# A change to a kernel

A Trainium2 kernel in raw Bass. Each change is traced through the code before it is run; then its result is given, and at the end why.

## The inputs

From the reference program:

~~~python
D_MODEL = 1024
BATCH = 1
SEQ = 256
DEPTH = 1
CHUNK = 64
SWA_HEADS = 16
SWA_KV_HEADS = 4
SWA_HEAD_DIM = 64
SWA_WINDOW = 128
SWA_WIN_CHUNKS = SWA_WINDOW // CHUNK
GDN_HEADS = 8
GDN_DK = 128
GDN_DV = 128
CONV_K = 4
N_GROUPS = 4
EXPERTS_PER_GROUP = 8
N_EXPERTS = N_GROUPS * EXPERTS_PER_GROUP
TOP_K = 2
D_EXPERT = 256
PLE_DIM = 256
LN_EPS = 1e-5
NORM_EPS = 1e-6
NEG_INF = -1e30
DN_ALPHA = (2 * DEPTH) ** 0.25
DN_BETA = (8 * DEPTH) ** -0.25
A_Q = SWA_HEADS * SWA_HEAD_DIM
A_KV = SWA_KV_HEADS * SWA_HEAD_DIM
B_QK = GDN_HEADS * GDN_DK
B_V = GDN_HEADS * GDN_DV
B_QKV = 2 * B_QK + B_V
SPLIT_SIZES = (A_Q, A_KV, A_KV, B_QKV, B_V, GDN_HEADS, GDN_HEADS, D_MODEL, D_MODEL)
IN_WIDTH = sum(SPLIT_SIZES)
kernel_name = 'hybrid_swa_sink_gdn_hmoe_deepnorm_block'
~~~

The reference program's inputs, by name, type and shape:

~~~text
x: float32 [1, 256, 1024]
p: float32 [1, 1, 256, 256]
w_in: float32 [1, 1024, 7696]
attn_sink: float32 [1, 16]
conv_w: float32 [1, 4, 3072]
a_log: float32 [1, 8]
dt_bias: float32 [1, 8]
gdn_norm_g: float32 [1, 128]
w_branch_a: float32 [1, 1024, 1024]
w_branch_b: float32 [1, 1024, 1024]
w_out: float32 [1, 1024, 1024]
ln1_g: float32 [1, 1024]
ln1_b: float32 [1, 1024]
w_route_group: float32 [1, 1024, 4]
b_route_group: float32 [1, 4]
w_route_expert: float32 [1, 1024, 32]
b_route_expert: float32 [1, 32]
w_exp_gate: float32 [1, 32, 1024, 256]
w_exp_up: float32 [1, 32, 1024, 256]
w_exp_down: float32 [1, 32, 256, 1024]
w_ple_gate: float32 [1, 1024, 1024]
b_ple_gate: float32 [1, 1024]
w_ple_proj: float32 [1, 256, 1024]
ln2_g: float32 [1, 1024]
ln2_b: float32 [1, 1024]
~~~

## The kernel

This version passes the check below. Parts that the changes do not touch are left out, as marked.

~~~python
import math
from contextlib import ExitStack
import concourse.bass as bass
from concourse import mybir
from concourse.alu_op_type import AluOpType as ALU
F32 = mybir.dt.float32
F32R = mybir.dt.float32r
I32 = mybir.dt.int32
U32 = mybir.dt.uint32
ACT = mybir.ActivationFunctionType
AX_X = mybir.AxisListType.X
P = 128
KB = 1024
D = 1024
T = 256
TT = T // P
KT = D // P
# ... lines 18 to 23 left out
TAPS = 4
U = H * TT
N_EXP = 32
N_GRP = 4
# ... lines 28 to 32 left out
ALPHA = 2.0 ** 0.25
LN_EPS = 1e-5
# ... lines 35 to 48 stand in the diff
    b += [("kva", "x", KT, KA, W)]
    b += [("z", "x", KT, ZB + W * i, W) for i in range(2)]
    b += [("ga", "x", KT, GA + W * i, W) for i in range(2)]
    b += [("gb", "x", KT, GB + W * i, W) for i in range(2)]
# ... lines 53 to 57 left out
    b += [("pg", "h", KT, W * i, W) for i in range(2)]
    return b
def build(nc, x, p, w_in, attn_sink, conv_w, a_log, dt_bias, gdn_norm_g, w_branch_a, w_branch_b, w_out,
          ln1_g, ln1_b, w_route_group, b_route_group, w_route_expert, b_route_expert,
# ... lines 62 to 78 stand in the diff
    with ctx:
        BASE = 17 * KB
# ... lines 81 to 91 left out
        before = perm("before", [P, P])
# ... lines 93 to 100 left out
        ab = perm("ab", [P, TT, 16])
# ... lines 102 to 122 left out
        rt_b = perm("rt_b", [P, N_GRP + N_EXP])
        iota_e = perm("iota_e", [P, N_EXP])
        iota_s = perm("iota_s", [P, SLOTS])
        lg = perm("lg", [P, TT, N_GRP + N_EXP])
# ... lines 127 to 141 left out
        STREAM = (cursor[0] + 127) // 128 * 128
        raw = at("raw", [P, RAWS, CHUNK, W], F32, STREAM)
        w_hi = at("w_hi", [P, RING, W], F32R, STREAM + 32 * KB)
        w_lo = at("w_lo", [P, RING, W], F32R, STREAM + 48 * KB)
# ... lines 146 to 149 left out
        def pair(name, off, kt=KT):
# ... lines 151 to 160 left out
        x_tok = area("x_tok", [P, TT, D], 92)
# ... lines 162 to 173 left out
        conv_in = area("conv_in", [P, 2, 4, TAPS - 1 + T], 60)
# ... lines 175 to 225 left out
        def block_bank(b):
            o = (len(blocks) - b) % 2 * 1024
            return dbank[:, o:o + 1024]
        def sem(name):
            return ctx.enter_context(nc.semaphore(name))
# ... lines 231 to 237 stand in the diff
        def wait(eng, s, v):
            if not isinstance(v, int) or v > 0:
# ... lines 240 to 242 left out
            def link(ins):
                n[0] += 1
                ins.then_inc(s, 1)
                return ins
            def settle():
                if n[0]:
                    eng.wait_ge(s, n[0])
            return link, settle
        kv_b = names.index("kva")
        last = {n: len(names) - 1 - names[::-1].index(n) for n in set(names)}
# ... lines 253 to 261 stand in the diff
        conv_ready, conv_th, conv_out = sem("conv_ready"), sem("conv_tanh"), sem("conv_out")
        squared, sq_summed, rs_ready, normed = sem("squared"), sem("sq_summed"), sem("rs_ready"), sem("normed")
# ... lines 264 to 308 left out
        def dtb_rows():
            return dtb[:].unsqueeze(1).to_broadcast([P, TT, H])
        def neg_rows():
            return neg_a[:].unsqueeze(1).to_broadcast([P, TT, H])
        def win_slices(b, k0, n):
# ... lines 314 to 336 stand in the diff
                for j, src in enumerate((w_exp_gate, w_exp_up)):
                    sp.dma_start(w_gu[s_][:, :, j, :],
                                 src[0, e].rearrange("o (k p) n -> p (o k) n", p=P)).then_inc(gu_load[s_], 16)
            def load_dn(s_, e):
                sp.dma_start(w_dn[s_][:], w_exp_down[0, e].rearrange("o (k p) n -> p (o k) n", p=P)
# ... lines 342 to 348 stand in the diff
                    sp.dma_start(x_again[:], x[0].rearrange("(t q) d -> q t d", q=P)).then_inc(x2_loaded, 16)
                if b == last["wa"]:
                    sp.wait_ge(ya_made, NC)
                    sp.dma_start(ln1g[:], ln1_g[0:1].to_broadcast([P, D])).then_inc(ln1_loaded, 16)
                    sp.dma_start(ln1b[:], ln1_b[0:1].to_broadcast([P, D])).then_inc(ln1_loaded, 16)
                    sp.dma_start(p_tok[:], p[0, 0].rearrange("(t q) d -> q t d", q=P)).then_inc(p_loaded, 16)
                if b == last["wo"]:
                    sp.wait_ge(block_read, last["wa"] + 1)
                    sp.dma_start(pleb[:], b_ple_gate[0:1].to_broadcast([P, D])).then_inc(pleb_loaded, 16)
                    sp.wait_ge(block_done, last["wa"] + 1)
# ... lines 359 to 371 stand in the diff
            sp.wait_ge(block_read, last["pp"] + 1)
            sp.dma_start(ln2g[:], ln2_g[0:1].to_broadcast([P, D])).then_inc(ln2_loaded, 16)
            sp.dma_start(ln2b[:], ln2_b[0:1].to_broadcast([P, D])).then_inc(ln2_loaded, 16)
            sp.wait_ge(lo_ready, len(slices))
            load_gu(3, bass.ds(3, 1))
            def quad_loads(r, i):
                for par in range(2):
                    for s_ in (2 * par, 2 * par + 1):
                        sp.wait_ge(gu_done, 32 * r + 4 * i + s_ - 3)
                        load_gu(s_, bass.ds(4 * i + s_, 1))
                    sp.wait_ge(dn_done, 32 * r + 4 * i + 2 * par - 2)
# ... lines 383 to 386 left out
            sp.wait_ge(rt_done, 1)
# ... lines 388 to 392 left out
            for t in range(TT):
                sp.wait_ge(h_ready, TT + t + 1)
                sp.dma_start(out[0, t * P:(t + 1) * P, :], h_tok[:, t, :]).then_inc(stored, 16)
            sp.wait_ge(stored, 16 * TT)
        @block.tensor
        def _(pe):
            mm, tr = nc.tensor.matmul, nc.tensor.transpose
            at_slice = [0]
            def slices_pe(n):
                for _ in range(n):
                    j = at_slice[0]
                    at_slice[0] += 1
                    b, kt = slices[j]
                    name, act_pair, kts, _, wd = blocks[b]
                    a_hi, a_lo = pairs[act_pair]
                    if kt == 0:
                        if b >= 2:
                            pe.wait_ge(block_read, b - 1)
                        if act_pair == "ya":
                            pe.wait_ge(ya_made, NC)
                        elif act_pair == "p":
                            pe.wait_ge(p_made, 1)
                    if act_pair in lo_before and blocks[b - 1][1] != act_pair and kt % 2 == 0:
                        pe.wait_ge(lo_made, lo_before[act_pair] + kt // 2 + 1)
                    pe.wait_ge(lo_ready, j + 1)
# ... lines 418 to 423 stand in the diff
                    elif name == "kva":
                        outs = [(cols[:, c * T:(c + 1) * T], c * P, None) for c in range(2)]
                        outs += [(cols[:, 512 + t * 256:768 + t * 256], 256, t) for t in range(TT)]
                    else:
                        outs = [(cols[:, t * 512:t * 512 + wd], 0, t) for t in range(TT)]
                    seen = set()
                    for o, c0, t in outs:
                        bank = c0 // 256 if t is None else ("b" if name == "kva" else t)
# ... lines 432 to 438 stand in the diff
                                ins = mm(o, a[:, kt, t * P:(t + 1) * P], w_[:, c0:wd], start=begin, stop=end,
                                         skip_group_check=True)
                    if kt == kts - 1:
                        ins.then_inc(block_done, 1)
                        pe.wait_ge(block_done, b + 1)
                        pe.nop().then_inc(slice_used, 1)
                    else:
                        ins.then_inc(slice_used, 1)
            def turn_tokens(src, banks=range(4), tile_ready=None):
                def turn(q, k, t):
                    return tr(xbank[:, q * 512 + k * T + t * P:q * 512 + k * T + (t + 1) * P],
                              src[:, t, (2 * q + k) * P:(2 * q + k + 1) * P], ident[:])
                if tile_ready:
                    pe.wait_ge(tile_ready, 1)
                    for q in banks:
                        for k in range(2):
                            turn(q, k, 0)
                    pe.wait_ge(tile_ready, TT)
                for q in banks:
                    for k in range(2):
                        for t in range(1 if tile_ready else 0, TT):
# ... lines 460 to 471 stand in the diff
            for t in range(TT):
                mm(xbank[:, t * H:(t + 1) * H], tri[:], decay_g[:, t, :], start=True, stop=True)
# ... lines 474 to 478 left out
            def norm_sums(n):
# ... lines 480 to 483 left out
                    pe.wait_ge(rs_ready, n - 1)
                for hh in range(2):
# ... lines 486 to 492 stand in the diff
            slices_pe(8)
            norm_sums(2)
            slices_pe(8)
# ... lines 496 to 528 left out
            pe.wait_ge(conv_out, 6)
# ... lines 530 to 556 left out
            def scan_a(n):
                t, b = n // 2, n % 2
                rows = slice(b * C, (b + 1) * C)
                tok = slice(n * C, (n + 1) * C)
# ... lines 561 to 603 left out
            def att_scores(c):
                if c == 0:
                    pe.wait_ge(block_read, kv_b + 1)
# ... lines 607 to 665 left out
            slices_pe(wo_mid - at_slice[0])
            pe.wait_ge(p_made, 1)
            pe.wait_ge(merged_ready, 2)
            turn_tokens(merged, range(2, 4))
# ... lines 670 to 677 stand in the diff
            mm(xbank[:, N_EXP:2 * N_EXP], ones[:], picked[:, 0, :], start=True, stop=False, skip_group_check=True)
            mm(xbank[:, N_EXP:2 * N_EXP], before[:], picked[:, 1, :], start=False, stop=True, skip_group_check=True)
            mm(xbank[:, 2 * N_EXP:3 * N_EXP], ones[:], picked[:, 0, :], start=True, stop=False, skip_group_check=True)
# ... lines 681 to 684 left out
            pe.wait_ge(block_read, len(blocks) - 1)
# ... lines 686 to 704 left out
            def scatter(m, par, hf):
                pe.wait_ge(ylo_ready, 2 * m + hf + 1)
# ... lines 707 to 754 left out
            def expert_pass(r):
# ... lines 756 to 759 left out
                if isinstance(r, int):
                    pe.wait_ge(block_read, len(blocks))
# ... lines 762 to 777 left out
        def _(act):
# ... lines 779 to 781 left out
            for dst, src in ((alog, a_log), (dtb, dt_bias)):
                act.dma_start(dst[:], src[0:1].to_broadcast([P, H])).then_inc(small_loaded, 16)
            act.dma_start(norm_g[:], gdn_norm_g[0:1].to_broadcast([P, P])).then_inc(small_loaded, 16)
            act.dma_start(conv_rows[0:TAPS * 24, :], conv_w[0].rearrange("k (c q) -> (k c) q", q=P)
                          ).then_inc(small_loaded, 16)
            act.dma_start(sink_all[:], attn_sink[0:1].to_broadcast([P, 2 * HP])).then_inc(small_loaded, 16)
            act.dma_start(rt_b[:, 0:N_GRP], b_route_group[0:1].to_broadcast([P, N_GRP])).then_inc(bias_loaded, 16)
# ... lines 789 to 795 stand in the diff
                if reader[name] == "scalar":
# ... lines 797 to 808 stand in the diff
                    for hs in range(2):
                        for hh in range(2):
# ... lines 811 to 816 left out
                    act.nop().then_inc(block_read, 1)
                elif name == "z":
                    if n == 0:
                        act.wait_ge(conv_out, 6)
                    fn(zg[:, :, n * W:(n + 1) * W], tok, ACT.Tanh, scale=0.5).then_inc(z_th, 1)
                elif name == "pp":
                    fn(acc[:, :, n * W:(n + 1) * W], tok, ACT.Copy, scale=0.5).then_inc(block_read, 1)
                elif name in ("ga", "gb"):
# ... lines 825 to 828 left out
                    fn((th_a if name == "ga" else th_b)[:, :, n * W:(n + 1) * W], tok, ACT.Tanh,
                       scale=0.5).then_inc(block_read, 1)
# ... lines 831 to 840 stand in the diff
            def slices_act(n):
                for _ in range(n):
                    j = at_slice[0]
# ... lines 844 to 855 stand in the diff
                        finish(end_slice[j - LEAD - 4])
            def pair_hi(name, n, banks=range(4)):
                hi = pairs[name][0]
                for q in banks:
# ... lines 860 to 867 stand in the diff
            act.wait_ge(small_loaded, 16 * 5)
            by_half = sink_all[:].rearrange("p (q two) -> p two q", two=2)
            for hh in range(2):
# ... lines 871 to 884 stand in the diff
            def norm_rs(n):
                act.wait_ge(sq_summed, n + 1)
                if n >= 2:
                    act.wait_ge(normed, n - 1)
                src = xbank[:, (n % 2) * 1024:(n % 2) * 1024 + 1024].rearrange("p (c t) -> p c t", c=4)
# ... lines 890 to 896 stand in the diff
            slices_act(8)
            norm_rs(2)
            slices_act(8)
# ... lines 900 to 913 left out
            for lev in range(1, 6):
                act.wait_ge(lev_prod, lev)
                fn(prod[:], xbank[:, 0:1024].rearrange("p (u c) -> p u c", u=U), ACT.Copy).then_inc(lev_copied, 1)
                slices_act(4)
            for n in range(NC):
# ... lines 919 to 922 left out
                fn(v_new[rows, :], xbank[rows, 0:1024], ACT.Copy).then_inc(vn_ready, 1)
                slices_act(1)
                act.wait_ge(o_done, n + 1)
                fn(o_tok[rows, t, :], xbank[rows, 1024:2048], ACT.Copy).then_inc(o_read, 1)
                slices_act(1)
            for c in range(NC):
# ... lines 929 to 934 left out
                fn(prT[0:kk], xbank[0:kk, 1024:2048].rearrange("p (c t) -> p c t", c=HP), ACT.Copy).then_inc(pt_read, 1)
                slices_act(ATT_SLICES[c][1])
                act.wait_ge(pv_done, c + 1)
                fn(pairs["ya"][0][:, :, c * C:(c + 1) * C], xbank[:, 0:512].rearrange("p (c t) -> p c t", c=HP),
                   ACT.Copy).then_inc(ya_hi, 1)
# ... lines 940 to 950 left out
            fn(pairs["p"][0][:], psX[:, 3, :].rearrange("p (k t) -> p k t", k=2), ACT.Copy).then_inc(p_hi, 1)
# ... lines 952 to 963 left out
            slices_act(pp_mid + LEAD - at_slice[0])
            pair_hi("h", 3)
# ... lines 966 to 972 stand in the diff
            slices_act(4)
            slices_act(len(slices) + LEAD - at_slice[0])
            finish(len(blocks) - 1)
            def take_gather(step, buf, part, a):
                act.wait_ge(gather_done, step + 1)
                k0 = 4 * part + 2 * a
                fn(gath[:, buf, k0:k0 + 2, :], psD[:, a, :].rearrange("p (k s) -> p k s", k=2),
                   ACT.Copy).then_inc(gath_ready, 1)
# ... lines 981 to 986 left out
            def expert_pass(r):
# ... lines 988 to 991 left out
                with act.Fori(0, N_EXP // 8) as i:
                    for q in range(4):
# ... lines 994 to 1004 left out
                        for hf in range(2):
                            act.wait_ge(dn_done, 2 * n + hf + 1)
# ... lines 1007 to 1016 left out
        def _(dve):
            v = nc.vector
            link, settle = chain(dve, vec)
# ... lines 1020 to 1038 stand in the diff
                            wt = conv_c[:, tap, ct0 + c:ct0 + c + 1]
                            src = xin[:, c, tap:tap + T]
# ... lines 1041 to 1048 left out
                    ins.then_inc(conv_ready, 1)
                elif name == "z":
                    dve.wait_ge(z_th, n + 1)
                    v.scalar_tensor_tensor(zg[:, :, c0:c0 + W], zg[:, :, c0:c0 + W], 1.0, tok, ALU.add, ALU.mult
                                           ).then_inc(block_read, 1)
                elif name == "wb":
                    dve.wait_ge(block_done, b + 1)
                    dve.wait_ge(block_read, last["gb"] + 1)
                    v.scalar_tensor_tensor(merged[:, :, c0:c0 + W], th_b[:, :, c0:c0 + W], 1.0, tok, ALU.add, ALU.mult
                                           ).then_inc(block_read, 1)
                elif name == "wa":
                    dve.wait_ge(block_done, b + 1)
# ... lines 1061 to 1064 left out
                    v.engine_nop().then_inc(block_read, 1)
# ... lines 1066 to 1069 left out
                elif name == "wo":
                    dve.wait_ge(block_done, b + 1)
                    dve.wait_ge(ax_ready, 1)
                    for t in range(TT):
# ... lines 1074 to 1076 left out
                        link(v.bn_stats(stats[:, t, n, :], h_tok[:, t, c0:c0 + W]))
                    v.engine_nop().then_inc(block_read, 1)
# ... lines 1079 to 1089 stand in the diff
                    for t in range(TT):
                        ins = v.tensor_tensor(th_p[:, t, c0:c0 + W], tok[:, t, :], pleb[:, c0:c0 + W], ALU.add)
                    ins.then_inc(block_read, 1)
                    dve.wait_ge(block_read, b + 1)
# ... lines 1094 to 1103 stand in the diff
                    dve.wait_ge(pg_th, n + 1)
                    cs = slice(n * W, (n + 1) * W)
                    link(v.scalar_tensor_tensor(acc[:, :, cs], th_p[:, :, cs], 1.0, acc[:, :, cs], ALU.add, ALU.mult))
# ... lines 1107 to 1112 left out
            def slices_dve(n):
                for _ in range(n):
# ... lines 1115 to 1125 stand in the diff
                        finish(end_slice[j - LEAD - 4])
            def pair_lo(name, n, banks=range(4)):
                hi, lo = pairs[name]
                for q in banks:
# ... lines 1130 to 1139 stand in the diff
            v.scalar_tensor_tensor(softb[:], soft[:], -1.0, soft[:], ALU.mult, ALU.max).then_inc(ab1, 1)
            dve.wait_ge(ab2, 1)
            link(v.scalar_tensor_tensor(soft[:], soft[:], 0.0, softb[:], ALU.max, ALU.add))
            link(v.tensor_scalar(beta[:], beta[:], 1.0, None, ALU.add))
            settle()
            v.scalar_tensor_tensor(decay_g[:], soft[:], -1.0, neg_rows(), ALU.mult, ALU.mult).then_inc(ab3, 1)
# ... lines 1146 to 1152 stand in the diff
            settle()
            v.tensor_tensor(to_end[:], xbank[:, 16:32].rearrange("p (t h) -> p t h", t=TT), gc[:], ALU.subtract
                            ).then_inc(cum_read, 1)
            def normalise(n):
                dst = (kT if n < 2 else qT)[:, 4 * (n % 2):4 * (n % 2) + 4, :]
# ... lines 1158 to 1164 stand in the diff
            slices_dve(8)
            normalise(2)
            slices_dve(8)
# ... lines 1168 to 1193 left out
            v.tensor_tensor(inv[:], eye_u, inv[:], ALU.subtract).then_inc(inv_ready, 1)
            link(v.tensor_tensor(invT[:], LT[:], level_mask[:, 0:1, :].to_broadcast([P, U, C]), ALU.mult))
            settle()
            v.tensor_tensor(invT[:], eye_u, invT[:], ALU.subtract).then_inc(inv_ready, 1)
# ... lines 1198 to 1201 left out
            for t in range(TT):
                dve.wait_ge(vtr, t + 1)
                v.tensor_tensor(vb[:, t, :].rearrange("p (h c) -> p h c", h=H),
                                xbank[:, t * D:(t + 1) * D].rearrange("p (h c) -> p h c", h=H),
                                beta_half[:, t, :].unsqueeze(2).to_broadcast([P, H, P]), ALU.mult).then_inc(vb_ready, 1)
            slices_dve(2)
            dve.wait_ge(cum_exp, 1)
            for t in range(TT):
                dve.wait_ge(ktr, t + 1)
                v.tensor_tensor(kdec[:, t, :].rearrange("p (h c) -> p h c", h=H),
                                xbank[:, t * D:(t + 1) * D].rearrange("p (h c) -> p h c", h=H),
                                to_end[:, t, :].unsqueeze(2).to_broadcast([P, H, P]), ALU.mult).then_inc(kdec_ready, 1)
            slices_dve(2)
            for lev in range(1, 6):
                slices_dve(2)
                if lev < 5:
                    dve.wait_ge(lev_join, 2 * lev - 1)
                    v.tensor_tensor(inv[:], inv[:], uv(2), ALU.subtract).then_inc(inv_ready, 1)
                dve.wait_ge(lev_join, min(2 * lev, 9))
                v.tensor_tensor(invT[:], invT[:], uv(0), ALU.subtract).then_inc(inv_ready, 1)
                slices_dve(2)
            for n in range(NC):
                t, b = n // 2, n % 2
                rows = slice(b * C, (b + 1) * C)
                if n > 0:
                    dve.wait_ge(ks_done, 2 * n - 1)
                    v.tensor_tensor(R[rows, :], vb[rows, t, :], xbank[rows, 0:1024], ALU.subtract).then_inc(r_ready, 1)
                slices_dve(2)
                if n < NC - 1:
# ... lines 1231 to 1234 left out
                    else:
                        dve.wait_ge(s_scaled, n)
                        v.tensor_tensor(S[:], S[:], src, ALU.add).then_inc(s_ready, 1)
                slices_dve(1)
            for c in range(NC):
# ... lines 1240 to 1270 left out
                hi, lo = pairs["ya"]
                v.tensor_tensor(lo[:, :, c * C:(c + 1) * C], xbank[:, 0:512].rearrange("p (c t) -> p c t", c=HP),
                                hi[:, :, c * C:(c + 1) * C].bitcast(F32), ALU.subtract).then_inc(ya_made, 1)
# ... lines 1274 to 1287 left out
            v.tensor_tensor(pairs["p"][1][:], psX[:, 3, :].rearrange("p (k t) -> p k t", k=2),
                            pairs["p"][0][:].bitcast(F32), ALU.subtract).then_inc(p_made, 1)
# ... lines 1290 to 1306 left out
            dve.wait_ge(ln1_loaded, 32)
            layer_norm(0, h_tok, ln1g, ln1b, h_ready)
# ... lines 1309 to 1315 stand in the diff
            settle()
            for t in range(TT):
# ... lines 1318 to 1341 left out
            v.tensor_tensor(r_small[:, 0, :], top8[:, :, 1, 1], top8[:, :, 1, 0], ALU.subtract).then_inc(rt_in, 1)
# ... lines 1343 to 1347 left out
            v.tensor_tensor(picked[:], hot[:, 0], hot[:, 1], ALU.add).then_inc(rt_picked, 1)
# ... lines 1349 to 1359 left out
                link(v.tensor_scalar(hot[:, 1, t, :], hot[:, 1, t, :], r_small[:, 5, t:t + 1], None, ALU.mult))
            settle()
# ... lines 1362 to 1368 stand in the diff
            link(v.scalar_tensor_tensor(posm[:, :, 0:N_EXP], pos, 1.0, picked[:], ALU.add, ALU.mult))
            link(v.tensor_reduce(n_max[:], xbank[:, 2 * N_EXP:3 * N_EXP], AX_X, ALU.max))
# ... lines 1371 to 1389 left out
            def expert_pass(r):
                if not isinstance(r, int):
# ... lines 1392 to 1395 left out
                    v.tensor_scalar(posm[:], posm[:], -float(SLOTS), None, ALU.add).then_inc(pass_shift, 1)
# ... lines 1397 to 1402 left out
                def add_outputs(m, hf):
                    cs = slice(hf * W, (hf + 1) * W)
                    for t in range(TT):
                        dve.wait_ge(sc_out, 4 * m + 2 * hf + t + 1)
                        dve.wait_ge(acc_added, 4 * m + 1)
                        v.tensor_tensor(acc[:, t, cs], acc[:, t, cs], psX[:, t, :], ALU.add).then_inc(acc_added, 1)
                def expert_pair(i, q, first=False):
# ... lines 1410 to 1426 left out
                    for hf in range(2):
                        dve.wait_ge(yhi_ready, 2 * n + hf + 1)
                        cs = slice(hf * W, (hf + 1) * W)
# ... lines 1430 to 1453 left out
        def _(pool):
            g_ = nc.gpsimd
            count_up, settle = chain(pool, pool_s)
            def link(ins):
                count_up(ins)
                settle()
# ... lines 1460 to 1513 left out
            pool.wait_ge(small_loaded, 16 * 5)
            g_.tensor_scalar(norm_g[:], norm_g[:], 0.5, None, ALU.mult).then_inc(z_free, 1)
            for n in range(4):
                pool.wait_ge(conv_out, n + 1)
# ... lines 1518 to 1523 left out
            g_.tensor_tensor(dec_up[:], d4(mask_upper[:]), dec_sub[:], ALU.subtract).then_inc(dec_masked, 1)
# ... lines 1525 to 1560 left out
def kernel(**inputs):
# ... lines 1562 to 1567 left out
    for name in _INS:
        a = _np.ascontiguousarray(inputs[name])
        arrays[f"in_{name}_dram"] = a
        args.append(nc.dram_tensor(f"in_{name}_dram", a.shape, _mybir.dt.from_np(a.dtype), kind="ExternalInput").ap())
    for i, (shape, dtype) in enumerate(_OUTS):
        dt = _mybir.dt.from_np(_np.dtype(dtype))
        args.append(nc.dram_tensor(f"out_{i}_dram", shape, dt, kind="ExternalOutput").ap())
# ... lines 1575 to 1577 left out
~~~

## The check

Each version is built for the chip and then run in the instruction-level simulator with its race detector on. The run must end, and the outputs must be finite and agree with the reference within bounds. A version can fail by a data race, a semaphore race, a deadlock, NaN or inf, wrong values, a read of memory that it has not written, or a refusal by the build. The simulator fills memory that was never written with NaN and refuses most reads of bytes that still belong to an earlier tile. The race detector takes semaphore waits and drains, with what follows from them, as order. Queue order serves between TensorE's matmuls and transposes, except in the row-tile case below; on another engine it does not order a compute instruction's write after an earlier compute instruction's read, whatever the distance. It also counts as data races, when nothing orders them, two engines on one PSUM bank and 32-partition quadrant, reads included; two matmuls from different row tiles of one tiling mode into one bank and quadrant; and two Pool instructions in which different Q7 cores both read or both write the same 16 partitions, the cores being counted from each operand's start partition. A wait on an engine's compute instruction covers its earlier compute instructions. Most reads of SBUF or PSUM bytes last written under another tensor's name are refused, padding included.

## Change 1, to the kernel above

~~~diff
--- before.py
+++ after.py
@@ -35,14 +35,14 @@
 NORM_EPS = 1e-6
 BIG = 1e30
 W = 512
+NARROW = ("ab", "rt")
 QA, KA, VA, QB, KB_, VB, ZB, BETA, GA, GB = 0, 1024, 1280, 1536, 2560, 3584, 4608, 5632, 5648, 6672
 LEAD = 5
 RING = 8
 CHUNK = 4
 RAWS = 4
 def plan_blocks():
-    b = [("ab", "x", KT, BETA, 16)]
-    b += [("k", "x", KT, KB_ + W * i, W) for i in range(2)]
+    b = [("k", "x", KT, KB_, W), ("ab", "x", KT, BETA, 16), ("k", "x", KT, KB_ + W, W)]
     b += [("q", "x", KT, QB + W * i, W) for i in range(2)]
     b += [("v", "x", KT, VB + W * i, W) for i in range(2)]
     b += [("qa", "x", KT, QA + W * i, W) for i in range(2)]
@@ -62,17 +62,26 @@
           w_exp_gate, w_exp_up, w_exp_down, w_ple_gate, b_ple_gate, w_ple_proj, ln2_g, ln2_b, out):
     blocks = plan_blocks()
     names = [b[0] for b in blocks]
-    slices = [(b, kt) for b, blk in enumerate(blocks) for kt in range(blk[2])]
-    first_slice = [next(j for j, s in enumerate(slices) if s[0] == b) for b in range(len(blocks))]
+    slices = []
+    for b, blk in enumerate(blocks):
+        if blk[0] in NARROW:
+            for kt in range(KT):
+                slices += [(b, kt)] + ([(b + 1, kt // 2)] if kt % 2 else [])
+        else:
+            slices += [(b, kt) for kt in range(blk[2]) if (b, kt) not in slices]
+    first_slice = [slices.index((b, 0)) for b in range(len(blocks))]
+    end_slice = {slices.index((b, blk[2] - 1)): b for b, blk in enumerate(blocks)}
     loads, place = [], {}
-    for b, blk in enumerate(blocks):
-        for k0 in range(0, blk[2], CHUNK):
-            n = min(CHUNK, blk[2] - k0)
-            for k in range(n):
-                place[first_slice[b] + k0 + k] = (len(loads), k)
-            loads.append((b, k0, n))
-    two_left = next(m for m, l in enumerate(loads) if blocks[l[0]][0] == "rt")
-    raw_place = [m % RAWS if m < two_left else 2 + (m - two_left) % 2 for m in range(len(loads))]
+    for b, kt in slices:
+        most = KT if blocks[b][0] in NARROW else CHUNK
+        if kt % most == 0:
+            loads.append((b, kt, min(most, blocks[b][2] - kt)))
+    for m, (b, k0, n) in enumerate(loads):
+        for k in range(n):
+            place[slices.index((b, k0 + k))] = (m, k)
+    last_load = [max(m for m, l in enumerate(loads) if l[0] == b) for b in range(len(blocks))]
+    raw_place = [m % RAWS for m in range(len(loads))]
+    raw_place[-5:] = [0, 1, 2, 3, 2]
     load_before = [max([q for q in range(m) if raw_place[q] == raw_place[m]], default=None) for m in range(len(loads))]
     last_slice_of = [max(j for j in place if place[j][0] == m) for m in range(len(loads))]
     ctx = ExitStack()
@@ -231,7 +240,8 @@
         load_sem = [sem(f"raw_loaded{m}") for m in range(RAWS)]
         hi_ready, lo_ready, slice_used = sem("hi_ready"), sem("lo_ready"), sem("slice_used")
         block_done, block_read = sem("block_done"), sem("block_read")
-        x_loaded, small_loaded, bias_loaded = sem("x_loaded"), sem("small_loaded"), sem("bias_loaded")
+        x_loaded = [sem(f"x_loaded{hf}") for hf in range(2)]
+        small_loaded, bias_loaded = sem("small_loaded"), sem("bias_loaded")
         ident_ready, biases_ready, consts = sem("ident_ready"), sem("biases_ready"), sem("consts")
         tr_done, hi_made, lo_made = sem("transposed"), sem("pair_hi_made"), sem("pair_lo_made")
         vec, act_s, pool_s = sem("vector_chain"), sem("scalar_chain"), sem("pool_chain")
@@ -253,9 +263,8 @@
         wa_mid = first_slice[last["wa"]] + 3
         wo_mid = first_slice[last["wo"] - 1] + 3
         pp_mid = first_slice[last["pp"]] + 1
-        end_slice = {first_slice[b] + blk[2] - 1: b for b, blk in enumerate(blocks)}
         lo_before = {"x": 0, "yb": 4, "m": 8, "h": 12}
-        reader = {n: "vector" if n in ("z", "wb", "wa", "wo", "rt", "pg") else "scalar" for n in names}
+        reader = {n: "vector" if n in ("ab", "z", "wb", "wa", "wo", "rt", "pg") else "scalar" for n in names}
         def readers_in_order(eng, b):
             if b and reader[names[b - 1]] != reader[names[b]]:
                 eng.wait_ge(block_read, b)
@@ -314,23 +323,42 @@
             name, _, _, off, wd = blocks[b]
             src = {"wa": w_branch_a, "wb": w_branch_b, "wo": w_out, "pg": w_ple_gate, "pp": w_ple_proj}.get(name, w_in)
             return src[0].rearrange("(k p) n -> p k n", p=P)[:, k0:k0 + n, off:off + wd]
+        conv_no = {b: i + 1 for i, b in enumerate(b for b in range(len(names)) if names[b] in ("k", "q", "v"))}
+        def column_half(b):
+            return [q for q in range(len(names)) if names[q] == names[b]].index(b)
+        def raw_slice(j):
+            m, q = place[j]
+            wd = blocks[slices[j][0]][4]
+            if blocks[slices[j][0]][0] in NARROW:
+                return raw[:, raw_place[m]].rearrange("p k n -> p (k n)")[:, q * wd:(q + 1) * wd]
+            return raw[:, raw_place[m], q, 0:wd]
+        def split_slice(j):
+            b = slices[j][0]
+            wd = blocks[b][4]
+            if blocks[b][0] in NARROW:
+                return w_hi[:, j % RING, 0:wd], w_hi[:, j % RING, wd:2 * wd]
+            return w_hi[:, j % RING, 0:wd], w_lo[:, j % RING, 0:wd]
         def bc(ap, dims):
             return ap.to_broadcast(dims)
         block = ctx.enter_context(nc.Block())
         @block.sync
         def _(sp):
-            sp.dma_start(x_tok[:], x[0].rearrange("(t p) d -> p t d", p=P)).then_inc(x_loaded, 16)
+            for hf in range(2):
+                cs = slice(hf * W, (hf + 1) * W)
+                sp.dma_start(x_tok[:, :, cs], x[0].rearrange("(t p) d -> p t d", p=P)[:, :, cs]
+                             ).then_inc(x_loaded[hf], 16)
             def load(m):
                 b, k0, n = loads[m]
                 wd = blocks[b][4]
                 if load_before[m] is not None:
                     sp.wait_ge(lo_ready, last_slice_of[load_before[m]] + 1)
-                dst = raw[:, raw_place[m], 0:n, 0:wd]
+                dst = raw[:, raw_place[m], 0:n, 0:wd] if names[b] not in NARROW else (
+                    raw[:, raw_place[m]].rearrange("p k n -> p (k n)")[:, 0:n * wd].rearrange("p (k n) -> p k n", n=wd))
                 if names[b] == "rt":
-                    rg = w_route_group[0].rearrange("(k p) n -> p k n", p=P)[:, k0:k0 + n]
-                    re = w_route_expert[0].rearrange("(k p) n -> p k n", p=P)[:, k0:k0 + n]
-                    sp.dma_start(raw[:, raw_place[m], 0:n, 0:N_GRP], rg).then_inc(load_sem[raw_place[m]], 16)
-                    sp.dma_start(raw[:, raw_place[m], 0:n, N_GRP:N_GRP + N_EXP], re).then_inc(load_sem[raw_place[m]], 16)
+                    rg = w_route_group[0].rearrange("(k p) n -> p k n", p=P)
+                    re = w_route_expert[0].rearrange("(k p) n -> p k n", p=P)
+                    sp.dma_start(dst[:, :, 0:N_GRP], rg).then_inc(load_sem[raw_place[m]], 16)
+                    sp.dma_start(dst[:, :, N_GRP:], re).then_inc(load_sem[raw_place[m]], 16)
                 else:
                     sp.dma_start(dst, win_slices(b, k0, n)).then_inc(load_sem[raw_place[m]], 16)
             def load_gu(s_, e):
@@ -342,7 +370,7 @@
                              ).then_inc(dn_load[s_], 16)
             for m, (b, k0, n) in enumerate(loads):
                 load(m)
-                if k0 + n < blocks[b][2]:
+                if m != last_load[b]:
                     continue
                 if b == last["wb"]:
                     sp.wait_ge(ds_done, NC - 1)
@@ -359,13 +387,14 @@
                     load_gu(0, bass.ds(0, 1))
                 if b == last["pp"]:
                     load_gu(1, bass.ds(1, 1))
-                if b == last["rt"]:
+                if b == last["pg"] - 1:
                     sp.wait_ge(block_read, last["wo"] + 1)
                     load_dn(3, bass.ds(3, 1))
                     sp.wait_ge(tr_done, 12)
                     load_dn(0, bass.ds(0, 1))
+                if b == last["pg"]:
                     load_dn(1, bass.ds(1, 1))
-                    sp.wait_ge(lo_ready, first_slice[names.index("rt")])
+                    sp.wait_ge(lo_ready, last_slice_of[len(loads) - 4] + 1)
                     load_gu(2, bass.ds(2, 1))
             sp.wait_ge(h_ready, TT)
             load_dn(2, bass.ds(2, 1))
@@ -418,6 +447,9 @@
                     hi, lo = w_hi[:, j % RING, :], w_lo[:, j % RING, :]
                     cols = block_bank(b)
                     parts = ((a_hi, hi), (a_lo, hi), (a_hi, lo))
+                    if name in NARROW:
+                        wd = 2 * wd
+                        parts = ((a_hi, hi), (a_lo, hi))
                     outs = []
                     if name in ("k", "q", "v", "qa"):
                         outs = [(cols[:, c * T:(c + 1) * T], c * P, None) for c in range(4)]
@@ -432,7 +464,7 @@
                         for q, (a, w_) in enumerate(parts):
                             begin = kt == 0 and q == 0 and bank not in seen
                             seen.add(bank)
-                            end = kt == kts - 1 and q == 2
+                            end = kt == kts - 1 and q == len(parts) - 1
                             if t is None:
                                 ins = mm(o, w_[:, c0:c0 + P], a[:, kt, :], start=begin, stop=end, skip_group_check=True)
                             else:
@@ -460,12 +492,13 @@
                             ins = turn(q, k, t)
                     ins.then_inc(tr_done, 1)
             pe.wait_ge(ident_ready, 1)
-            pe.wait_ge(x_loaded, 16)
-            turn_tokens(x_tok)
+            for hf in range(2):
+                pe.wait_ge(x_loaded[hf], 16)
+                turn_tokens(x_tok, range(2 * hf, 2 * hf + 2))
             slices_pe(4)
             pe.wait_ge(small_loaded, 16 * 5)
             tr(xbank[:, 0:TAPS * 24], conv_rows[0:TAPS * 24, :], ident[0:TAPS * 24, 0:TAPS * 24]).then_inc(cw_tr, 1)
-            slices_pe(4 + 12)
+            slices_pe(24)
             pe.wait_ge(ab3, 1)
             pe.wait_ge(cw_ready, 1)
             pe.wait_ge(consts, 1)
@@ -486,7 +519,7 @@
                     o0 = (n % 2) * 1024 + hh * 512
                     ins = mm(xbank[:, o0:o0 + 512], ones[:], sq[:, 2 * hh:2 * hh + 2, :], start=True, stop=True)
                 ins.then_inc(sq_summed, 1)
-            slices_pe(12)
+            slices_pe(4)
             norm_sums(0)
             slices_pe(8)
             norm_sums(1)
@@ -670,8 +703,8 @@
             slices_pe(pp_mid - at_slice[0])
             turn_tokens(h_tok, tile_ready=h_ready)
             slices_pe(1)
-            slices_pe(8)
-            slices_pe(4)
+            slices_pe(11)
+            slices_pe(5)
             pe.wait_ge(rt_picked, 1)
             pe.wait_ge(lo_made, 16)
             mm(xbank[:, 0:N_EXP], before[:], picked[:, 0, :], start=True, stop=True)
@@ -789,7 +822,7 @@
             act.dma_start(rt_b[:, N_GRP:], b_route_expert[0:1].to_broadcast([P, N_EXP])).then_inc(bias_loaded, 16)
             def evacuate(b):
                 name, _, _, off, wd = blocks[b]
-                n = b - names.index(name)
+                n = column_half(b)
                 cols = block_bank(b)
                 chan = cols.rearrange("p (c t) -> p c t", c=4)
                 tok = cols.rearrange("p (t n) -> p t n", t=TT)
@@ -797,12 +830,10 @@
                     readers_in_order(act, b)
                 if reader[name] == "scalar" or name == "z":
                     act.wait_ge(block_done, b + 1)
-                if name == "ab":
-                    fn(ab[:], tok[:, :, 0:16], ACT.Copy).then_inc(block_read, 1)
-                elif name in ("k", "q", "v"):
-                    if b >= 3:
-                        act.wait_ge(conv_ready, b - 2)
-                    fn(conv_in[:, b % 2, :, TAPS - 1:], chan, ACT.Copy).then_inc(block_read, 1)
+                if name in ("k", "q", "v"):
+                    if conv_no[b] >= 3:
+                        act.wait_ge(conv_ready, conv_no[b] - 2)
+                    fn(conv_in[:, conv_no[b] % 2, :, TAPS - 1:], chan, ACT.Copy).then_inc(block_read, 1)
                 elif name == "qa":
                     fn(qaT[:, 4 * n:4 * n + 4, :], chan, ACT.Copy, scale=0.125).then_inc(block_read, 1)
                 elif name == "kva":
@@ -831,10 +862,10 @@
             def finish(b):
                 name = names[b]
                 if name in ("k", "q", "v"):
-                    act.wait_ge(conv_ready, b)
+                    act.wait_ge(conv_ready, conv_no[b])
                     fn(conv_t[:], conv_y[:], ACT.Tanh, scale=0.5).then_inc(conv_th, 1)
                 elif name == "pg":
-                    n = b - names.index(name)
+                    n = column_half(b)
                     act.wait_ge(pg_in, n + 1)
                     fn(th_p[:, :, n * W:(n + 1) * W], th_p[:, :, n * W:(n + 1) * W], ACT.Tanh,
                        scale=0.5).then_inc(pg_th, 1)
@@ -844,12 +875,11 @@
                     at_slice[0] += 1
                     if j < len(slices):
                         m, q = place[j]
-                        wd = blocks[slices[j][0]][4]
                         if q == 0:
                             act.wait_ge(load_sem[raw_place[m]], load_count(m))
                         if j >= RING:
                             act.wait_ge(slice_used, j - RING + 1)
-                        fn(w_hi[:, j % RING, 0:wd], raw[:, raw_place[m], q, 0:wd], ACT.Copy).then_inc(hi_ready, 1)
+                        fn(split_slice(j)[0], raw_slice(j), ACT.Copy).then_inc(hi_ready, 1)
                     if j - LEAD in end_slice:
                         evacuate(end_slice[j - LEAD])
                     if j - LEAD - 4 in end_slice:
@@ -860,8 +890,8 @@
                     act.wait_ge(tr_done, 4 * n + q + 1)
                     fn(hi[:, 2 * q:2 * q + 2, :], psX[:, q, :].rearrange("p (k t) -> p k t", k=2),
                        ACT.Copy).then_inc(hi_made, 1)
+            pair_hi("x", 0)
             slices_act(LEAD)
-            pair_hi("x", 0)
             slices_act(4)
             act.wait_ge(cw_tr, 1)
             fn(conv_c[:], xbank[:, 0:TAPS * 24].rearrange("p (k c) -> p k c", k=TAPS), ACT.Copy).then_inc(cw_ready, 1)
@@ -871,14 +901,14 @@
                 ins = fn(sink[hh * C:(hh + 1) * C, :], by_half[hh * C:(hh + 1) * C, hh, :], ACT.Copy)
             ins.then_inc(sink_ready, 1)
             act.wait_ge(biases_ready, 1)
-            slices_act(4)
+            slices_act(15)
             act.wait_ge(ab1, 1)
             link(fn(softb[:], softb[:], ACT.Exp, scale=-1.0))
             settle()
             fn(softb[:], softb[:], ACT.Ln, bias=one[:, 0:1])
             fn(neg_a[:], alog[:], ACT.Exp)
             fn(beta[:], ab[:, :, 0:H], ACT.Exp, scale=-1.0).then_inc(ab2, 1)
-            slices_act(12)
+            slices_act(9)
             act.wait_ge(cum_read, 1)
             fn(to_end[:], to_end[:], ACT.Exp)
             fn(g_chunk[:], g_chunk[:], ACT.Exp).then_inc(cum_exp, 1)
@@ -890,7 +920,7 @@
                 link(fn(rs[:, n % 2], src, ACT.Ln, bias=eps_l2[:, 0:1]))
                 settle()
                 fn(rs[:, n % 2], rs[:, n % 2], ACT.Exp, scale=-0.5).then_inc(rs_ready, 1)
-            slices_act(12)
+            slices_act(4)
             norm_rs(0)
             slices_act(8)
             norm_rs(1)
@@ -966,7 +996,7 @@
             for t in range(TT):
                 fn(hk_hi[:, t, :], h_tok[:, t, :], ACT.Copy).then_inc(hk_hi_ready, 1)
             slices_act(1)
-            slices_act(8)
+            slices_act(11)
             act.wait_ge(rt_in, 1)
             fn(g8[:, :, 0:N_GRP], g8[:, :, 0:N_GRP], ACT.Exp)
             fn(r_small[:, 0, :], r_small[:, 0, :], ACT.Exp).then_inc(rt_exp, 1)
@@ -1020,19 +1050,24 @@
             at_slice = [0]
             def evacuate(b):
                 name, _, _, off, wd = blocks[b]
-                n = b - names.index(name)
+                n = column_half(b)
                 cols = block_bank(b)
                 tok = cols.rearrange("p (t n) -> p t n", t=TT)
                 c0 = n * W
                 if reader[name] == "vector":
                     readers_in_order(dve, b)
-                if name in ("k", "q", "v"):
-                    if b == 1:
+                if name == "ab":
+                    dve.wait_ge(block_done, b + 1)
+                    link(v.tensor_copy(ab[:], tok[:, :, 0:wd]))
+                    settle()
+                    v.tensor_tensor(ab[:], ab[:], tok[:, :, wd:2 * wd], ALU.add).then_inc(block_read, 1)
+                elif name in ("k", "q", "v"):
+                    if conv_no[b] == 1:
                         dve.wait_ge(cw_ready, 1)
                     dve.wait_ge(block_read, b + 1)
-                    if b > 1:
-                        dve.wait_ge(conv_out, b - 1)
-                    xin = conv_in[:, b % 2]
+                    if conv_no[b] > 1:
+                        dve.wait_ge(conv_out, conv_no[b] - 1)
+                    xin = conv_in[:, conv_no[b] % 2]
                     ct0 = {"q": 0, "k": 8, "v": 16}[name] + 4 * n
                     for tap in range(TAPS):
                         for c in range(4):
@@ -1079,11 +1114,9 @@
                 elif name == "rt":
                     dve.wait_ge(block_done, b + 1)
                     dve.wait_ge(bias_loaded, 32)
-                    for t in range(TT):
-                        ins = v.tensor_tensor(lg[:, t, :], tok[:, t, 0:wd], rt_b[:], ALU.add)
-                        if t == 0:
-                            link(ins)
-                    ins.then_inc(block_read, 1)
+                    link(v.tensor_tensor(lg[:], tok[:, :, 0:wd], rt_b[:].unsqueeze(1).to_broadcast([P, TT, wd]), ALU.add))
+                    settle()
+                    v.tensor_tensor(lg[:], lg[:], tok[:, :, wd:2 * wd], ALU.add).then_inc(block_read, 1)
                 elif name == "pg":
                     dve.wait_ge(block_done, b + 1)
                     dve.wait_ge(pleb_loaded, 16)
@@ -1094,10 +1127,10 @@
                     v.engine_nop().then_inc(pg_in, 1)
             def finish(b):
                 name = names[b]
-                n = b - names.index(name)
+                n = column_half(b)
                 if name in ("k", "q", "v"):
                     dst = {"k": kT, "q": qT, "v": vT}[name]
-                    dve.wait_ge(conv_th, b)
+                    dve.wait_ge(conv_th, conv_no[b])
                     v.scalar_tensor_tensor(dst[:, 4 * n:4 * n + 4, :], conv_t[:], 1.0, conv_y[:], ALU.add, ALU.mult
                                            ).then_inc(conv_out, 1)
                 elif name == "pg":
@@ -1115,11 +1148,9 @@
                     j = at_slice[0]
                     at_slice[0] += 1
                     if j < len(slices):
-                        m, q = place[j]
-                        wd = blocks[slices[j][0]][4]
+                        hi, lo = split_slice(j)
                         dve.wait_ge(hi_ready, j + 1)
-                        v.tensor_tensor(w_lo[:, j % RING, 0:wd], raw[:, raw_place[m], q, 0:wd],
-                                        w_hi[:, j % RING, 0:wd].bitcast(F32), ALU.subtract).then_inc(lo_ready, 1)
+                        v.tensor_tensor(lo, raw_slice(j), hi.bitcast(F32), ALU.subtract).then_inc(lo_ready, 1)
                     if j - LEAD in end_slice:
                         evacuate(end_slice[j - LEAD])
                     if j - LEAD - 4 in end_slice:
@@ -1130,10 +1161,10 @@
                     dve.wait_ge(hi_made, 4 * n + q + 1)
                     v.tensor_tensor(lo[:, 2 * q:2 * q + 2, :], psX[:, q, :].rearrange("p (k t) -> p k t", k=2),
                                     hi[:, 2 * q:2 * q + 2, :].bitcast(F32), ALU.subtract).then_inc(lo_made, 1)
+            pair_lo("x", 0)
             slices_dve(LEAD)
-            pair_lo("x", 0)
-            slices_dve(8)
-            dve.wait_ge(block_read, 1)
+            slices_dve(19)
+            dve.wait_ge(block_read, names.index("ab") + 1)
             dve.wait_ge(small_loaded, 16 * 5)
             link(v.tensor_tensor(soft[:], ab[:, :, H:2 * H], dtb_rows(), ALU.add))
             settle()
@@ -1146,7 +1177,7 @@
             link(v.reciprocal(beta[:], beta[:]))
             settle()
             v.tensor_scalar(beta_half[:], beta[:], 0.5, None, ALU.mult).then_inc(beta_ready, 1)
-            slices_dve(12)
+            slices_dve(9)
             dve.wait_ge(cum_done, 1)
             link(v.tensor_copy(gc[:], xbank[:, 0:16].rearrange("p (t h) -> p t h", t=TT)))
             link(v.tensor_copy(g_chunk[:], xbank[:, 32:64].rearrange("p (n h) -> p n h", n=NC)))
@@ -1158,7 +1189,7 @@
                 dve.wait_ge(rs_ready, n + 1)
                 v.scalar_tensor_tensor(dst, dst, 1.0 if n < 2 else P ** -0.5, rs[:, n % 2], ALU.mult, ALU.mult
                                        ).then_inc(normed, 1)
-            slices_dve(12)
+            slices_dve(4)
             normalise(0)
             slices_dve(8)
             normalise(1)
@@ -1309,7 +1340,7 @@
             slices_dve(pp_mid + LEAD - at_slice[0])
             pair_lo("h", 3)
             slices_dve(1)
-            slices_dve(8)
+            slices_dve(11)
             dve.wait_ge(block_read, last["rt"] + 1)
             for t in range(TT):
                 link(v.tensor_copy(g8[:, t, 0:N_GRP], lg[:, t, 0:N_GRP]))
@@ -1362,7 +1393,7 @@
             for t in range(TT):
                 link(v.scalar_tensor_tensor(comb[:, t, 0:N_EXP], hot[:, 0, t, :], r_small[:, 4, t:t + 1],
                                             hot[:, 1, t, :], ALU.mult, ALU.add))
-            slices_dve(4)
+            slices_dve(5)
             dve.wait_ge(rt_cum, 1)
             pos = xbank[:, 0:2 * N_EXP].rearrange("p (t e) -> p t e", t=TT)
             dve.wait_ge(rt_picked, 1)
~~~

### Trace

1. Inventory, in diff order.
- `NARROW`; `plan_blocks`: the order becomes k0, ab, k1.
- `slices`, `end_slice`, `loads`, `place`, `last_load`, `raw_place`: narrow blocks interleave with the next block, and narrow loads take 8 slices.
- `x_loaded` becomes two semaphores. `reader`: ab moves to the Vector engine.
- New helpers `conv_no`, `column_half`, `raw_slice`, `split_slice`.
- SP: x in halves, flat narrow raw views, and moved `load_dn(0/1/3)` and `load_gu(2)`.
- PE: narrow matmuls 2·wd wide with two parts; new slice counts.
- Scalar and Vector: counts, `pair_hi`/`pair_lo` for x moved first, ab and rt evacuations that add two halves.

2. Slice order. b0: j0-7. Then (1,0),(1,1),(2,0) and so on give j8-19, with (1,7) at 18 and (2,3) at 19. (2,4..7) are j20-23, and b3 starts at 24, as before. `end_slice` is {7:0, 18:1, 23:2}. With R the first rt slice, (rt,7) is R+10, (pg0,3) is R+11, pg0 ends at R+15 and pg1 at R+23. Block ends stay in block order, so `pe.wait_ge(block_done, b + 1)` matches its own increment.

3. Could interleaved accumulation groups clear each other? `block_bank` gives b1 and b2 opposite 1024-column halves, and t picks one 512-column bank within a half. Each bank gets one start, at kt 0 and q 0. The end flag is q == 1 for two parts. No bank gets a second start while its groups are open.

4. PSUM reuse. PE at (2,0), j10, waits `block_read` 1, which Scalar gives at call j=12. Scalar needs `slice_used` 5 there, already met. (3,0) at j24 waits `block_read` 2, given by Vector at call j=23 after `block_done` 2 from j18. No cycle. The increments run Scalar, Vector (`readers_in_order` waits 1), Scalar (waits 2), so no two increments compete for a value.

5. Narrow arithmetic. Scalar writes `w_hi[..,0:wd]`, Vector writes the low part to `w_hi[..,wd:2*wd]`, and PE reads 0:32 or 0:72 after `lo_ready`. The parts give a_hi and a_lo times [hi|lo]; the evacuation adds both halves, so every product is present. Ring reuse: Scalar waits `slice_used`, and Vector's write follows `hi_ready`, which inherits that wait. PE reads no unwritten column.

6. Evacuations. ab: a copy from PSUM, `settle()`, then an add with one SBUF and one PSUM input, legal on this engine. rt: [P,2,36] plus the broadcast bias, `settle()`, then the second half. The Trainium skill allows at most one tensor input from PSUM, and both adds have exactly one. The later ab reader waits `names.index("ab") + 1` = 2.

7. Convolution. `conv_no` is 1 to 6 for b 0,2,3,4,5,6, which equals the old b, so the buffers `conv_in[:, conv_no % 2]` keep their pattern. Call j=12 evacuates b0 and j=16 finishes it (conv_out 1). j=28 evacuates b2, waiting conv_out 1, and j=32 finishes it. k0 is now earlier; are its constants ready? Scalar waits `biases_ready` after 9 calls, before j=12, and Vector waits `cw_ready` and then `block_read` 1, inheriting that. The line that zeroes the padding is left out, but Vector formerly reached it by the same Scalar wait.

8. Start of the run. x halves: q 0-1 read columns 0-511 and q 2-3 the rest, each behind its own semaphore. `turn_tokens` still increments `tr_done` four times. The conv_rows transpose overwrites bank 0 of xbank after `lo_made` 2 was waited at kt 2. Closed.

9. Early counts. PE 4+24 = 28, then +4 = 32. Scalar 5+4+15 = 24, +9 = 33, +4 = 37. Vector 5+19 = 24, +9 = 33, +4 = 37. The old sums were also 32, 37 and 37. Scalar waits ab1 after j23, and Vector gives it after j23. Then ab2, ab3 and PE's wait after j27 follow. PE j24-27 need calls that follow ab2, which do not depend on PE's ab3 wait. No deadlock.

10. `norm_sums(0)` writes xbank[0:1024], where Vector reads the cumulative sums. Formerly PE's j31 needed `lo_ready` 32, issued after `cum_read`; now Vector reads after j32, so that cover is gone. Does a direct wait stand? Lines 480 to 483 of `norm_sums` are left out, with room for several waits before `rs_ready`. Nothing printed shows a race or rules it out. If the wait is there, it does not block: Vector's first 33 calls need `slice_used` 25 at most.

11. Raw slots. Load 2 (ab, 8·16 = 128 elements) and rt (8·36 = 288) fit 2048. Load 6 reuses slot 2 and waits `lo_ready` 19, after slice 18, whose loads are all issued before load 6. Load 7 waits 20. The q == 0 wait occurs once per load, before its other slices. `load_count` is left out.

12. Tail slots. The last five loads are rt 0, pg0 1 and 2, pg1 3 and 2. `load_gu(2)` waits for the last slice of load L-4, (pg0,3) at R+11, past (rt,7). So slots 0 and 1, the only ones free under the old `two_left` rule, are both finished. `load_gu(3)` still waits `len(slices)`. `load_dn(0)`, `(1)` and `(3)` only move later.

13. SP at the tail: load L-1 waits for R+15's low part, which Vector makes within its 11 calls (R+5 to R+15) before routing. No cycle.

14. Tail counts. PE takes 11 (to R+10, rt done), then 5 (to R+15, pg0 done), then waits `rt_picked`. Vector evacuates rt at R+15, routes, then takes 5 (R+16 to R+20); R+20 evacuates pg0 with `block_done` already given, before `rt_cum`. Scalar's j=R+20 needs `slice_used` R+13, met. PE's (pg0,0) at R+2 waits for pp's read, which Scalar makes at call R+4. pg0 has no `lo_made` wait, but each pg0 kt follows rt slices that waited for the same or a later pair.

15. PE's slices after the rank matmuls are in left-out lines. 8 remain where 12 did; Scalar's matching line uses `len(slices) + LEAD - at_slice[0]`. A fixed 12 there would run past the list, but no printed line shows one.

16. Weighing. No printed line gives a fault. The riskiest access is `load_gu(2)` over raw slots 0 and 1, closed by `sp.wait_ge(lo_ready, last_slice_of[len(loads) - 4] + 1)`. The residual risks are the unseen lines of steps 10 and 15. The forecast is a pass.

Verdict before the run: it passes the check (chance of passing: 82 in 100).

### Result

The version passed the check.

## Why change 1 passed

A near version failed with a semaphore race:

~~~text
SemaphoreRace: PE (I-455) waits for semaphore $109 x_loaded >= 16, which can be met by SP (I-190) (incremented it to 16) and also by SP (I-191) (incremented it to 32): on hardware the wait may pass after either.
~~~

From that version to this one (the hunks that bear on the fault; 14 others are left out):

~~~diff
--- before.py
+++ after.py
@@ -242,5 +241,6 @@
         hi_ready, lo_ready, slice_used = sem("hi_ready"), sem("lo_ready"), sem("slice_used")
         block_done, block_read = sem("block_done"), sem("block_read")
-        x_loaded, small_loaded, bias_loaded = sem("x_loaded"), sem("small_loaded"), sem("bias_loaded")
+        x_loaded = [sem(f"x_loaded{hf}") for hf in range(2)]
+        small_loaded, bias_loaded = sem("small_loaded"), sem("bias_loaded")
         ident_ready, biases_ready, consts = sem("ident_ready"), sem("biases_ready"), sem("consts")
         tr_done, hi_made, lo_made = sem("transposed"), sem("pair_hi_made"), sem("pair_lo_made")
@@ -343,5 +346,6 @@
             for hf in range(2):
                 cs = slice(hf * W, (hf + 1) * W)
-                sp.dma_start(x_tok[:, :, cs], x[0].rearrange("(t p) d -> p t d", p=P)[:, :, cs]).then_inc(x_loaded, 16)
+                sp.dma_start(x_tok[:, :, cs], x[0].rearrange("(t p) d -> p t d", p=P)[:, :, cs]
+                             ).then_inc(x_loaded[hf], 16)
             def load(m):
                 b, k0, n = loads[m]
@@ -490,10 +494,10 @@
             pe.wait_ge(ident_ready, 1)
             for hf in range(2):
-                pe.wait_ge(x_loaded, 16 * (hf + 1))
+                pe.wait_ge(x_loaded[hf], 16)
                 turn_tokens(x_tok, range(2 * hf, 2 * hf + 2))
             slices_pe(4)
             pe.wait_ge(small_loaded, 16 * 5)
             tr(xbank[:, 0:TAPS * 24], conv_rows[0:TAPS * 24, :], ident[0:TAPS * 24, 0:TAPS * 24]).then_inc(cw_tr, 1)
-            slices_pe(16)
+            slices_pe(24)
             pe.wait_ge(ab3, 1)
             pe.wait_ge(cw_ready, 1)
~~~

The easiest place to break was the split load of `x_tok`. The kernel before the change issued one DMA and waited for `x_loaded` to reach 16. With two DMAs on one counter, 16 no longer says which half has landed.

The near version did this: both copies used `.then_inc(x_loaded, 16)`, and PE ran `pe.wait_ge(x_loaded, 16 * (hf + 1))`. The message names PE (I-455) waiting for 16, which SP (I-190) or SP (I-191) may supply. Only the first wait is ambiguous; 32 needs both DMAs.

This version makes `x_loaded` a list, increments `x_loaded[hf]`, and waits with `pe.wait_ge(x_loaded[hf], 16)` before transposing q 0-1 or q 2-3. Each counter has one DMA and one value to wait for, so the wait covers exactly the 512 columns about to be read.

The deciding rule comes from the message: different increments may not be able to meet one wait, unless the one it does not count is ordered after the wait or after the increments it counts. The Trainium skill's DMA page supports it: issue order does not give completion order, and partial completions of two DMAs sharing a semaphore can fill a count early. Stale transposes on a chip are therefore possible in the near version; that was not run.

The one other differing line printed, `slices_pe(16)` against `slices_pe(24)`, changes a slice count and not this wait; the 14 hunks left out cannot be judged here. In this version `k` comes before `ab`, and `conv_no` keeps the convolution counters at 1 to 6, although the block indices are now 0, 2, 3, 4, 5, 6.

The trace in hindsight. The forecast was right. Step 8 decided it: each x half is "behind its own semaphore". It did not spell out the ambiguity that a shared counter would create, and step 16 named `load_gu(2)` as the riskiest access instead.

Step 7's padding remark rested on a left-out line. Step 10 left open whether `norm_sums` waits for the cumulative reads, and step 15 left open the slice counts in unseen PE lines. The pass settles these for the simulator: no race was reported on those reads and the run ended. It does not show which unseen line gives the order.

To carry over. When one DMA is split so that a consumer can start on the first part, check that each part has its own semaphore, or that the later part's DMA is ordered after the wait or after the earlier part's completion; a wait for 16 on a counter shared by unordered DMAs does not identify the part that has landed.
